# A change to a kernel

A Trainium2 kernel in Tile. Each change is traced through the code before it is run; then its result is given, and at the end why.

## The inputs

From the reference program:

~~~python
D_MODEL = 2048
BATCH = 1
SEQ = 256
DEPTH = 2
N_MIXERS = 2
N_MLA_LAYERS = (DEPTH + 1) // 2
N_SSM_LAYERS = DEPTH // 2
D_FF = 4 * D_MODEL
RMS_EPS = 1e-6
MLA_HEADS = 16
QK_NOPE_DIM = 128
QK_ROPE_DIM = 64
QK_HEAD_DIM = QK_NOPE_DIM + QK_ROPE_DIM
V_HEAD_DIM = 128
Q_LORA_RANK = 512
KV_LORA_RANK = 512
MLA_IN_DIM = Q_LORA_RANK + KV_LORA_RANK + QK_ROPE_DIM
ROPE_THETA = 10000.0
Q_BLOCK = 128
SSM_EXPAND = 2
SSM_D_INNER = SSM_EXPAND * D_MODEL
SSM_HEAD_DIM = 64
SSM_HEADS = SSM_D_INNER // SSM_HEAD_DIM
SSM_GROUPS = 8
SSM_HEADS_PER_GROUP = SSM_HEADS // SSM_GROUPS
SSM_STATE = 128
SSM_CONV_WIDTH = 4
SSM_CHUNK = 256
SSM_CONV_DIM = SSM_D_INNER + 2 * SSM_GROUPS * SSM_STATE
SSM_IN_DIM = SSM_D_INNER + SSM_CONV_DIM + SSM_HEADS
kernel_name = "hybrid_mla_mamba2_sqrelu_trunk"
~~~

The reference program's inputs, by name, type and shape:

~~~text
x: float32 [1, 256, 2048]
positions: int32 [1, 256]
mix_norm_g: float32 [2, 2048]
mlp_norm_g: float32 [2, 2048]
mlp_w_in: float32 [2, 2048, 8192]
mlp_w_out: float32 [2, 8192, 2048]
mla_w_in: float32 [1, 2048, 1088]
mla_q_norm_g: float32 [1, 512]
mla_w_uq: float32 [1, 512, 3072]
mla_kv_norm_g: float32 [1, 512]
mla_w_ukv: float32 [1, 512, 4096]
mla_qk_norm_q: float32 [1, 192]
mla_qk_norm_k: float32 [1, 192]
mla_w_o: float32 [1, 2048, 2048]
ssm_w_in: float32 [1, 2048, 10304]
ssm_conv_w: float32 [1, 4, 6144]
ssm_conv_b: float32 [1, 6144]
ssm_dt_bias: float32 [1, 64]
ssm_a_log: float32 [1, 64]
ssm_d: float32 [1, 64]
ssm_norm_g: float32 [1, 4096]
ssm_w_out: float32 [1, 4096, 2048]
~~~

## The kernel

This version passes the check below. Parts that the changes do not touch are left out, as marked.

~~~python
import math
from contextlib import ExitStack
import numpy as np
import concourse.bacc as bacc
import concourse.bass as bass
import concourse.tile as tile
from concourse import bass_utils, mybir
F32 = mybir.dt.float32
F32R = mybir.dt.float32r
I32 = mybir.dt.int32
AF = mybir.ActivationFunctionType
ALU = mybir.AluOpType
AX = mybir.AxisListType
PSUM = bass.MemoryType.PSUM
# ... lines 15 to 40 left out
class Unit:
    def __init__(self, key, nk, n, loads, make):
        self.key, self.nk, self.n, self.loads, self.make = key, nk, n, loads, make
class Load:
    def __init__(self, pool, src):
        self.pool, self.src, self.tile = pool, src, None
class Flow:
    def __init__(self, nc, pools, seq, ahead):
        self.nc, self.pools, self.ahead = nc, pools, ahead
        self.units = [u for entry in seq for u in entry(self)]
        self.loaded, self.done, self.at = 0, 0, 0
        self.split = {}
    def fetch(self, ld, cuts=None, beside=None):
        n = ld.src.shape[-1]
        ld.tile = self.pools[ld.pool].tile([P, 1024], F32, tag=ld.pool, name=f"w{ld.pool}{self.loaded}")
# ... lines 56 to 59 left out
    def load(self, upto, cuts=None, beside=None):
        while self.loaded < min(upto, len(self.units)):
# ... lines 62 to 64 left out
    def halves(self, raw, n, step=None):
        nc = self.nc
        h = self.pools["wh"].tile([P, 1024], F32R, tag="wh", name=f"wh{self.done}")
        lo = self.pools["wl"].tile([P, 1024], F32R, tag="wl", name=f"wl{self.done}")
# ... lines 69 to 73 left out
    def narrow_halves(self, raw):
        nc = self.nc
        out = []
        for q, p in enumerate(("wh", "wl")):
            t = self.pools[p].tile([P, 1024], F32R, tag=p, name=f"{p}{self.done}")
            v = t.rearrange("p (k r n) -> p k r n", r=2, n=64)
            w = raw.rearrange("p (k n) -> p k n", n=64)[:, 8 * q:8 * q + 8]
            nc.scalar.activation(v[:, :, 0], w, AF.Copy)
            nc.vector.tensor_tensor(v[:, :, 1], w, v[:, :, 0].bitcast(F32), ALU.subtract)
            out.append(t)
        return out
    def convert(self, upto):
        while self.done < min(upto, len(self.units)):
            self.load(self.done + 1)
            self.split[self.done] = self.units[self.done].make()
            self.done += 1
    def next(self, key):
        j, u = self.at, self.units[self.at]
        assert u.key == key, (u.key, key)
        self.load(j + 1 + self.ahead[0])
        self.convert(j + 1 + self.ahead[1])
        self.at += 1
        return u, self.split.pop(j)
    def more(self, key):
        return self.at < len(self.units) and self.units[self.at].key == key
    def piece(self, key):
        while True:
            u, (h, lo) = self.next(key)
            n = u.nk * u.n
            end = not self.more(key)
            yield (u.nk, h[:, :n].rearrange("p (k n) -> p k n", k=u.nk),
                   lo[:, :n].rearrange("p (k n) -> p k n", k=u.nk), end)
            if end:
                return
def classical(key, src, nk=4, n=512):
    def units(flow):
        out = []
        if n == 64:
            ld = Load("raw", src)
            return [Unit(key, nk, n, [ld], lambda: flow.narrow_halves(ld.tile))]
        for k in range(0, nk, 2):
            ld = Load("raw", src[:, k * n:(k + 2) * n])
            first = key == ("ain", "c", 0)
            out.append(Unit(key, 2, n, [ld], lambda ld=ld, f=first: flow.halves(ld.tile, 2 * n, 512 if f else None)))
        return out
    return units
def part(key, src):
    def units(flow):
        ld = Load("raw", src)
        return [Unit(key, 2, 512, [ld], lambda: flow.halves(ld.tile, 1024))]
    return units
def seven(layer, p, src):
    state = {}
    def quarter(d, i, j):
        return src[2 * i + d // 2, 2 * p + j][:, (d % 2) * 1024:(d % 2) * 1024 + 1024]
    def unit(flow, name, d):
        nc = flow.nc
        st = state.setdefault(d, {})
        add = lambda out, a, b: nc.vector.tensor_tensor(st[out].tile, st[a].tile, st[b].tile, ALU.add)
        halves = lambda q: flow.halves(st[q].tile, 1024)
        def make():
            if name == "N7":
                add("b22", "b12", "b22")
                out = halves("b22")
                if d in LATE5:
                    nc.gpsimd.dma_start(st["b12"].tile, quarter(d, 0, 0), accum_op=ALU.add)
                return out
            if name == "N5" and d not in LATE5:
                add("b12", "b11", "b12")
                return halves("b12")
            if name == "N6":
                add("b11", "b11", "b22")
                out = halves("b11")
                nc.gpsimd.dma_start(st["b11"].tile, quarter(d, 1, 0), accum_op=ALU.add)
                return out
            return halves({"M1": "b11", "N4": "b11", "N5": "b12"}.get(name, name))
        def load(k, pool, q):
            st[k] = Load(pool, quarter(d, *q))
            return st[k]
        loads = {"M1": lambda: [load("b11", "rx", (0, 0))],
                 "N7": lambda: [load("b12", B12, (0, 1)), load("b22", "raw", (1, 1))],
# ... lines 155 to 160 stand in the diff
        nc = self.nc
        pool = lambda name, bufs, **kw: ctx.enter_context(tc.tile_pool(name=name, bufs=bufs, **kw))
        self.c = pool("const", 1)
        self.st = pool("stat", 24)
        self.res = pool("res", 1)
        self.xtp = pool("xt", 8)
        self.k4 = pool("k4", 8)
        self.s2 = pool("s2", 8)
        self.gb = pool("gb", 2)
        self.wp = {"raw": pool("raw", 6), "wh": pool("wh", 4), "wl": pool("wl", 4)}
        self.queue, self.pump = [], None
        self.nsm = 0
        self.uid = 0
    def name(self, s):
        self.uid += 1
        return f"{s}_{self.uid}"
    def banks(self, ctx, *sizes):
        pools = [ctx.enter_context(self.tc.tile_pool(name=name, bufs=n, space=PSUM, reuse_waits="tile"))
                 for name, n in zip(("acc", "sm", "yp"), sizes)]
        self.acc, self.sm, self.yp = pools + pools[-1:] * (3 - len(pools))
    def ps(self, pool, name):
        return pool.tile([P, 512], F32, tag=pool.name, name=self.name(name))
    def later(self, n, fn):
        self.queue.append([n, fn])
    def tick(self):
        ready = []
        for e in self.queue:
            e[0] -= 1
        ready = [e for e in self.queue if e[0] < 0]
        self.queue = [e for e in self.queue if e[0] >= 0]
        for e in ready:
            e[1]()
        if self.pump:
            self.pump()
    def drain(self):
        while self.queue:
            self.tick()
    def stat(self, n):
        return self.st.tile([P, 16], F32, tag="st", name=self.name("st"))[:, :n]
    def scratch(self):
        return self.s2.tile([P, 512], F32, tag="s2", name=self.name("s2"))
    def acc_tile(self):
        return self.ps(self.acc, "acc")
    def bank(self, wide=True):
        if wide == "acc":
            return self.acc_tile()
        self.nsm += 1
        if wide and self.nsm % 2:
            return self.ps(self.yp, "yp")
        return self.ps(self.sm, "sm")
    def ktile(self, pool, dt=F32R):
        return pool.tile([P, 4, 256], dt, tag=pool.name, name=self.name(pool.name))
    def rsqrt(self, ssq, n, width, eps=EPS, scale=None):
        nc = self.nc
        r = self.stat(n)
        if width:
            ssq, v = self.stat(n), ssq
            nc.gpsimd.tensor_scalar(ssq, v, 1.0 / width, eps, ALU.mult, ALU.add)
        nc.gpsimd.tensor_tensor(r, ssq, self.mhalf[:, :n], ALU.pow)
        return r
    def square_sum(self, src, acc, scale=1.0):
        n = src.shape[-1]
        junk = self.scratch()
        self.nc.scalar.activation(junk[:, :n], src, AF.Square, scale=scale, accum_out=acc)
    def split_out(self, h, lo, src):
        self.nc.scalar.activation(h, src, AF.Copy)
        self.nc.vector.tensor_tensor(lo, src, h.bitcast(F32), ALU.subtract)
    def transposes(self, src, h, lo, t, wide=True):
        sl = slice(t * P, (t + 1) * P)
        self.transposed(src, h[:, :, sl], lo[:, :, sl], wide)
    def transposed(self, src, h, lo, wide=True):
        b = self.bank(wide)
        for j in range(4):
            self.nc.tensor.transpose(b[:, j * P:(j + 1) * P], src[:, j * P:(j + 1) * P], self.ident)
        self.split_out(h, lo, b.rearrange("p (k n) -> p k n", k=4))
    def block(self, keys, lhs, n=512, accs=None, first=True, last=True, mid=()):
        nc = self.nc
        if accs is None:
# ... lines 239 to 268 left out
    def narrow_block(self, key, tiles, then, lag=1):
        nc = self.nc
        w = [t.rearrange("p (k n) -> p k n", n=P) for t in self.flow.next(key)[1]]
        acc = self.bank(False)
        for kt in range(16):
            for i in range(2):
                nc.tensor.matmul(acc[:, :256], w[kt // 8][:, kt % 8], tiles[kt // 4][i][:, kt % 4],
                                 start=kt == 0 and i == 0, stop=kt == 15 and i == 1)
        s = self.scratch()
        nc.vector.tensor_copy(s[:, :256], acc[:, :256])
        def fold():
            b = self.bank(False)
# ... lines 281 to 286 left out
    def from_tiles(self, tiles, off=0):
# ... lines 288 to 298 left out
        t = self.gb.tile([P, 512], F32, tag="gb", name=self.name("gb"))
# ... lines 300 to 324 left out
    def set_rstd(self, ssq):
# ... lines 326 to 328 left out
        keep = self.rs_pool[self.phase % 2]
        self.phase += 1
        self.nc.gpsimd.tensor_copy(keep[:, 0:2], r)
        self.nc.gpsimd.tensor_scalar(keep[:, 2:4], r, 0.5, None, ALU.mult)
        self.rs = [keep[:, t:t + 1] for t in range(2)]
        self.rsh = [keep[:, 2 + t:3 + t] for t in range(2)]
# ... lines 335 to 338 left out
    def start(self, seq):
# ... lines 340 to 347 left out
        bank = self.ps(self.sm, "warmed")
        for _ in range(WARM):
            nc.tensor.matmul(bank, warm[:, :P], warm, start=True, stop=True)
# ... lines 351 to 395 left out
        for n, at in enumerate(X_AT):
            self.later(at, lambda n=n: stats(n))
    def mlp(self, layer, gain):
        with ExitStack() as ctx:
            self.banks(ctx, 4, 2, 2)
            mp = ctx.enter_context(self.tc.tile_pool(name="mlp", bufs=1, reuse_waits="tile"))
            for name, n in (("rx", 4), ("ry", 1)):
                self.flow.pools[name] = ctx.enter_context(self.tc.tile_pool(name=name, bufs=n, reuse_waits="tile"))
            self.flow.ahead = (4, 3)
            self.mlp_body(mp, layer, gain)
    def combinations(self, mp, xa):
        nc = self.nc
        f, S = {}, {}
        def whole(i, t):
            pool = "rx" if len(f) < 3 else "ry"
            f[i, t] = self.flow.pools[pool].tile([P, 1024], F32, tag=pool, name=self.name("xf"))
# ... lines 412 to 422 left out
        def one():
# ... lines 424 to 426 left out
            put("N5", a22, mp)
            f["s1"] = a22
        def two():
            put("N7", less(f[0, 1], f[0, 1], f[0, 0]), mp)
            put("N6", less(f[0, 0], f[0, 0], f["s1"]), mp)
# ... lines 432 to 436 left out
    def mlp_body(self, mp, layer, gain):
# ... lines 438 to 454 left out
        S, steps = self.combinations(mp, xa)
        S["M1"], S["N4"], S["M2"] = xa[0, 0], xa[1, 1], xa[1, 0]
        out, bank, v, count = {}, {}, {}, {}
        due = []
        at = [0.0, 0.0]
# ... lines 460 to 477 left out
        def after(name, p):
            if name == "M1":
                v["m1"] = self.scratch()
                nc.scalar.activation(v["m1"], bank["M1"], AF.Copy)
            elif name in ("N5", "N6"):
# ... lines 483 to 486 left out
                sub(w, bank["N6"], v["m1"])
                plus(c, bank["N5"], w)
                plus(w, bank["N7"], w)
                plus(e, bank["N7"], c)
                v["w"], v["c"] = w, c
                turn(relu_in_place(e, 1), p, 1, 1, TR[0])
            elif name == "N4":
                sub(v["w"], bank["N4"], v["w"])
                turn(relu_in_place(v["w"], 1), p, 0, 1, TR[1])
            elif name == "M2":
                plus(v["m1"], bank["M2"], v["m1"])
                turn(relu_in_place(v["m1"], 0), p, 0, 0, TR[2])
            elif name == "N3":
                plus(v["c"], bank["N3"], v["c"])
# ... lines 501 to 505 left out
        for tok in tokens:
            key = (tok[0], layer) + tok[1:]
            if tok[0] == "s":
# ... lines 509 to 512 left out
                if count.setdefault(name, 0) % 4 == 0:
                    pool = self.sm if name == "N7" else self.acc
                    bank[name] = pool.tile([P, 512], F32, tag=pool.name, name=self.name("st"))
                count[name] += 1
                self.products([bank[name]], key, lambda k, t: [x[:, k] for x in S[name]], d,
# ... lines 518 to 521 left out
            elif tok[0] == "c":
                _, p, j, o = tok
                if o == 0:
                    out["c"] = pair_of_banks(self.yp if j else self.acc)
# ... lines 526 to 534 left out
            else:
                _, p, nb, o = tok
                if o == 0:
                    out[nb] = pair_of_banks(self.yp)
# ... lines 539 to 551 left out
            accs = self.block(keys, lhs_u(7))
            if gain is not None:
                self.finalize(nb, accs)
            else:
                for t in range(2):
                    self.result(t, nb, slice(0, 512), accs[t])
        if gain is not None:
            self.boundary_end()
    def result(self, t, nb, cols, acc):
        x = self.x[t][nb][:, cols]
        self.nc.vector.tensor_tensor(x, acc[:, cols], x, ALU.add)
        self.nc.sync.dma_start(self.out[t * P:(t + 1) * P, nb * 512 + cols.start:nb * 512 + cols.stop], x)
    def last_block(self, keys, lhs):
        units = [(wh, wl) for key in keys for nk, wh, wl, end in self.flow.piece(key)]
        for t, cols in ((0, slice(0, 512)), (1, slice(0, 256)), (1, slice(256, 512))):
            acc = self.acc_tile()
            for i, (wh, wl) in enumerate(units):
                for q in range(2):
                    ah, al = lhs(2 * i + q, t)
                    for a, w in ((ah, wh), (al, wh), (ah, wl)):
                        self.nc.tensor.matmul(acc[:, cols], a, w[:, q, cols], start=i + q == 0 and w is wh and a is ah,
                                              stop=i == len(units) - 1 and q == 1 and w is wl)
            self.result(t, 3, cols, acc)
    def rope_tables(self, mp):
        nc = self.nc
        self.cc = mp.tile([P, 4, 64], F32, name="cc")
        self.ss = mp.tile([P, 4, 64], F32, name="ss")
        posf = self.stat(2)
        nc.vector.tensor_copy(posf, self.pos)
        ang = mp.tile([P, 2, 2, 32], F32, name="ang")
        inv = self.cst[:, C_INV:C_INV + 32]
        raw = mp.tile([P, 2, 32], F32, name="angr")
        for t in range(2):
            nc.vector.tensor_scalar(raw[:, t], inv, posf[:, t:t + 1], None, ALU.mult)
        hi = mp.tile([P, 2, 32], F32R, name="angh")
        nc.vector.tensor_copy(hi, raw)
        nc.vector.tensor_copy(ang[:, 0], hi.bitcast(F32))
        nc.vector.tensor_tensor(ang[:, 1], raw, hi.bitcast(F32), ALU.subtract)
        a2 = ang.rearrange("p a t f -> p (a t f)")
        tot = mp.tile([P, 128], F32, name="angs")
        pr = mp.tile([P, 128], F32, name="angp")
        rd = mp.tile([P, 128], F32, name="angq")
        def fraction(v, c=MAGIC):
            nc.vector.tensor_scalar(rd, v, c, c, ALU.add, ALU.subtract)
            nc.vector.tensor_tensor(v, v, rd, ALU.subtract)
        parts = inv_two_pi_parts()
        nc.vector.tensor_scalar(tot, a2, parts[4], None, ALU.mult)
        nc.vector.tensor_scalar(pr, a2, parts[3], None, ALU.mult)
        nc.vector.tensor_tensor(tot, tot, pr, ALU.add)
        for i in (2, 1, 0):
            nc.vector.tensor_scalar(pr, a2, parts[i], None, ALU.mult)
            if i == 0:
                fraction(pr, 2 * MAGIC)
            fraction(pr)
            nc.vector.tensor_tensor(tot, tot, pr, ALU.add)
        fraction(tot)
        f = tot[:, 0:64]
        nc.vector.tensor_tensor(f, tot[:, 0:64], tot[:, 64:128], ALU.add)
        nc.vector.tensor_scalar(rd[:, 0:64], f, MAGIC, MAGIC, ALU.add, ALU.subtract)
        nc.vector.tensor_tensor(f, f, rd[:, 0:64], ALU.subtract)
        nc.vector.tensor_scalar(f, f, 0.4999999, -0.4999999, ALU.min, ALU.max)
        self.later(3, lambda: self.rope_trig(mp, f, pr))
    def rope_trig(self, mp, f, pr):
        nc = self.nc
        sn = pr[:, 0:64]
        cs = pr[:, 64:128]
        with self.tc.issue_after(self.flow.last.ins):
            nc.scalar.activation(sn, f, AF.Sin, scale=2 * math.pi)
            nc.scalar.activation(cs, f, AF.Sin, scale=math.pi)
        nc.vector.tensor_tensor(cs, cs, cs, ALU.mult)
        nc.vector.tensor_scalar(cs, cs, -2.0, 1.0, ALU.mult, ALU.add)
        sn3 = sn.rearrange("p (t f) -> p t f", t=2)
        cs3 = cs.rearrange("p (t f) -> p t f", t=2)
        for h in range(2):
            cv = self.cc.rearrange("p (t h) f -> p t h f", t=2)[:, :, h, :]
            sv = self.ss.rearrange("p (t h) f -> p t h f", t=2)[:, :, h, :]
            nc.gpsimd.tensor_copy(cv[:, :, 0:32], cs3)
# ... lines 629 to 635 stand in the diff
        a = mp.tile([P, 4, 64], F32, tag="ropea", name=self.name("ra"), bufs=1).rearrange("p (t h) f -> p t h f", t=2)[:, :, 0:m]
        b = mp.tile([P, 4, 64], F32, tag="ropeb", name=self.name("rb"), bufs=1).rearrange("p (t h) f -> p t h f", t=2)[:, :, 0:m]
        nc.gpsimd.tensor_tensor(a, x, cc, ALU.mult)
        nc.gpsimd.tensor_tensor(b[:, :, :, 0:32], x[:, :, :, 32:64], ss[:, :, :, 0:32], ALU.mult)
        nc.gpsimd.tensor_tensor(b[:, :, :, 32:64], x[:, :, :, 0:32], ss[:, :, :, 32:64], ALU.mult)
        nc.gpsimd.tensor_tensor(x, a, b, ALU.add)
    def latent(self, accs, gain, tiles):
        nc = self.nc
        ssq = self.stat(2)
        for t in range(2):
            self.square_sum(accs[t], ssq[:, t:t + 1], scale=self.rs[t])
        r = self.rsqrt(ssq, 2, 512)
        r2 = self.stat(2)
        nc.vector.tensor_tensor(r2, r, self.rs_pool[(self.phase - 1) % 2][:, 0:2], ALU.mult)
        g = self.gain_tile(gain)
        fns = []
        for t in range(2):
            cn = self.scratch()
            nc.vector.scalar_tensor_tensor(cn, accs[t], r2[:, t:t + 1], g, ALU.mult, ALU.mult)
            fns.append(lambda t=t, cn=cn: self.transposes(cn, tiles[0], tiles[1], t))
        return fns
    def mla(self, gain):
        nc, d = self.nc, self.d
        with ExitStack() as ctx:
            mp = ctx.enter_context(self.tc.tile_pool(name="mla", bufs=1, reuse_waits="tile"))
            self.mla_body(mp, gain)
    def mla_body(self, mp, gain):
        nc, d = self.nc, self.d
        cq = [mp.tile([P, 4, 256], F32R, name=f"cq{i}") for i in range(2)]
        ckv = [mp.tile([P, 4, 256], F32R, name=f"ckv{i}") for i in range(2)]
        mask = mp.tile([P, 384], F32, name="mask")
        def setup():
            nc.gpsimd.memset(mask[:, P:256], 0.0)
            for o in (0, 256):
                nc.scalar.activation(mask[:, o:o + P], self.cst[:, C_MQ:C_MQ + P], AF.Copy)
            self.rope_tables(mp)
        self.later(2, setup)
        xT = self.from_tiles(self.xT)
        accs = self.block([("ain", "c", q) for q in range(4)], xT)
        for fn in self.latent(accs, d["kvg"], ckv):
            self.later(3, fn)
        accs = self.block([("ain", "q", q) for q in range(4)], xT)
        lat = self.latent(accs, d["qg"], cq)
        kro = mp.tile([P, 2, 64], F32, name="kro")
        krss = mp.tile([P, 4], F32, name="krss")
        kraw = mp.tile([P, 2, 64], F32, name="kraw")
        def k_rope(b):
            for t in range(2):
                nc.vector.tensor_scalar(kraw[:, t], b[:, t * 64:(t + 1) * 64], self.rs[t], None, ALU.mult)
                for h in range(2):
                    self.square_sum(kraw[:, t], krss[:, 2 * t + h:2 * t + h + 1], scale=HD ** -0.5)
                nc.vector.tensor_tensor(kro[:, t], kraw[:, t], self.cst[:, C_GK + 128:C_GK + 192], ALU.mult)
            nc.vector.tensor_scalar(krss, krss, EPS, None, ALU.add)
        self.narrow_block(("ain", "r", 0), self.xT, k_rope)
        gq = self.cst[:, C_GQ:C_GQ + HD]
        gk = self.cst[:, C_GK:C_GK + HD]
        cqT, ckvT = self.from_tiles([cq]), self.from_tiles([ckv])
        oT = [(self.ktile(self.k4), self.ktile(self.k4)) for _ in range(4)]
        U = [dict() for _ in range(UNITS)]
        def s0q(u):
            U[u]["q"] = self.block([("uq", u)], cqT, n=384)
        def q_stats(u):
            accs = U[u]["q"]
            ssq = self.stat(4)
            for t in range(2):
                for h in range(2):
                    self.square_sum(accs[t][:, h * HD:(h + 1) * HD], ssq[:, 2 * t + h:2 * t + h + 1])
            U[u]["qr"] = self.rsqrt(ssq, 4, HD)
        def q_norm(u):
            accs, r = U[u]["q"], U[u]["qr"]
            qn = mp.tile([P, 2, 2 * HD], F32, tag="qn", name=f"qn{u}", bufs=2)
            for turned in (True, False):
                for t in range(2):
                    for h in range(2):
                        o, i, n = (256 + h * 64, P, 64) if turned else (h * P, 0, P)
                        nc.vector.scalar_tensor_tensor(qn[:, t, o:o + n], accs[t][:, h * HD + i:h * HD + i + n],
                                                       r[:, 2 * t + h:2 * t + h + 1], gq[:, i:i + n], ALU.mult, ALU.mult)
                if turned:
                    self.rope(mp, qn[:, :, 256:384].rearrange("p t (h f) -> p t h f", h=2))
            U[u]["qn"] = qn
        def s0kv(u, mid=()):
            accs = self.block([("ukv", u)], ckvT, mid=mid)
            v = mp.tile([P, 2, 2, P], F32, tag="v", name=f"v{u}", bufs=3)
# ... lines 719 to 726 left out
        def k_norm(u):
            accs, r = U[u]["kv"], U[u]["kr"]
            kn = mp.tile([P, 2, 2 * HD], F32, tag="kn", name=f"kn{u}", bufs=2)
# ... lines 730 to 736 left out
        def s1(u, name):
            src = U[u][name + "n"]
            dst = self.ktile(self.xtp, F32)
            for i in range(2):
                b = self.bank()
# ... lines 742 to 747 left out
                v = b[:, :parts * 256].rearrange("p (k n) -> p k n", k=parts)
                if (i == 0) == (name == "q"):
                    nc.vector.tensor_copy(dst[:, 2 * i:2 * i + parts], v)
                else:
                    nc.scalar.activation(dst[:, 2 * i:2 * i + parts], v, AF.Copy)
            U[u][name + "T"] = dst
        def s2(u):
            qT, kT = U[u]["qT"], U[u]["kT"]
            p = self.ktile(self.xtp, F32).rearrange("p a b -> p (a b)")
            mx, nm, sm, rc = self.stat(4), self.stat(4), self.stat(4), self.stat(4)
            spans = ((0, P), (P, 384))
            parts = ((0, P), (P, 256))
            bs = [self.bank() for h in range(2)]
            for h in range(2):
                for o, n in parts:
                    nc.tensor.matmul(bs[h][:, o:o + n], qT[:, h, o:o + P], kT[:, h, :n], start=o == 0, stop=False,
                                     skip_group_check=o > 0)
            for o, n in parts:
                for h in range(2):
                    r = slice(64 * h, 64 * h + 64)
                    nc.tensor.matmul(bs[h][:, o:o + n], qT[r, 2, o:o + P], kT[r, 2, :n], start=False, stop=True,
                                     skip_group_check=o > 0)
            for h in range(2):
                b = bs[h]
                for i, (a, z) in enumerate(spans):
                    j = 2 * h + i
                    nc.vector.tensor_tensor_reduce(p[:, h * 384 + a:h * 384 + z], b[:, a:z], mask[:, a:z], 1.0, LEAST,
                                                   ALU.add, ALU.max, mx[:, j:j + 1])
                U[u]["nm"] = nc.vector.tensor_scalar(nm[:, 2 * h:2 * h + 2], mx[:, 2 * h:2 * h + 2], -SCALE, None, ALU.mult)
                for i, (a, z) in enumerate(spans):
                    j = 2 * h + i
                    v = p[:, h * 384 + a:h * 384 + z]
                    nc.scalar.activation(v, v, AF.Exp, bias=nm[:, j:j + 1], scale=SCALE, accum_out=sm[:, j:j + 1])
                nc.vector.reciprocal(rc[:, 2 * h:2 * h + 2], sm[:, 2 * h:2 * h + 2])
                for i, (a, z) in enumerate(spans):
                    j = 2 * h + i
                    nc.vector.tensor_scalar(p[:, h * 384 + a:h * 384 + z], p[:, h * 384 + a:h * 384 + z], rc[:, j:j + 1],
                                            None, ALU.mult)
            U[u]["p"] = p
        def s3(u):
            p = U[u]["p"]
            pT = self.ktile(self.xtp, F32).rearrange("p a b -> p (a b)")
            for h in range(2):
                b = self.bank()
                for i in range(3):
                    nc.tensor.transpose(b[:, i * P:(i + 1) * P], p[:, h * 384 + i * P:h * 384 + (i + 1) * P], self.ident)
                if h == 0:
                    nc.vector.tensor_copy(pT[:, 0:384], b[:, 0:384])
                else:
                    nc.scalar.activation(pT[:, 384:768], b[:, 0:384], AF.Copy)
            U[u]["pT"] = pT
        def s4(u):
            pT, v = U[u]["pT"], U[u]["v"]
            b = self.bank()
            for h in range(2):
                o = h * 256
                nc.tensor.matmul(b[:, o:o + 256], v[:, 0, h], pT[:, h * 384:h * 384 + 256], start=True, stop=False)
                nc.tensor.matmul(b[:, o + P:o + 256], v[:, 1, h], pT[:, h * 384 + 256:h * 384 + 384], start=False, stop=True)
            h, lo = oT[u // 2]
            k = (u % 2) * 2
            self.split_out(h[:, k:k + 2], lo[:, k:k + 2], b.rearrange("p (k n) -> p k n", k=2))
            U[u].clear()
        lhs = self.from_tiles(oT)
        wo = lambda nb, qs: [("wo", q, nb) for q in qs]
        def wob(nb, q, accs=None):
            return self.block(wo(nb, [q]), self.from_tiles(oT, 4 * q), accs=accs, first=q == 0, last=q == 3)
        s0kv(0, lat)
        self.rope(mp, kro.unsqueeze(2))
        s0q(0)
        q_stats(0)
        k_norm(0)
        s0q(1)
        q_norm(0)
        q_stats(1)
        s0kv(1)
        q_norm(1)
        k_norm(1)
        a0 = a1 = None
# ... lines 826 to 836 stand in the diff
                s4(u - 1)
            s2(u)
            if u + 2 < UNITS:
                with self.tc.issue_after(U[u]["nm"].ins):
                    q_norm(u + 2)
                s0kv(u + 2)
            elif u == UNITS - 2:
                wob(0, 1, a0)
# ... lines 845 to 850 stand in the diff
        wob(1, 1, a1)
        s4(UNITS - 1)
# ... lines 853 to 860 stand in the diff
    def ssm(self, gain):
        with ExitStack() as ctx:
            self.banks(ctx, 4, 4)
            sp = ctx.enter_context(self.tc.tile_pool(name="ssm", bufs=1, reuse_waits="tile"))
            dp = ctx.enter_context(self.tc.tile_pool(name="cum", bufs=1, space=bass.MemoryType.DRAM))
            self.ssm_body(sp, dp, gain)
    def ssm_body(self, sp, dp, gain):
        nc, d, cst = self.nc, self.d, self.cst
        lhs_x = self.from_tiles(self.xT)
        xT, rs = self.xT, self.rs
        dt = sp.tile([P, 2, 64], F32, name="dt")
        cumT = sp.tile([P, 2, 64], F32, name="cumT")
        edge = sp.tile([P, 2, 64], F32, name="edge")
        cumD = dp.tile([32, 2 * S], F32, name="cumD")
        cb, fm, xg, xd, yT, ws = {}, {}, {}, {}, {}, {}
        ready, gated = set(), set()
        cm, decayed, brought, asked, last, turn_of = {}, {}, {}, set(), [-99.0], [0]
        at, due = [0.0, 0.0], []
        count = [0]
        def when(us, fn):
            count[0] += 1
            due.append((at[0] + us, count[0], fn))
        def small(us, fn, gap=2.6):
            at[1] = max(at[0] + us, at[1] + gap)
            when(at[1] - at[0], fn)
        def move(us):
            at[0] += us
            while due and min(due)[0] <= at[0]:
                e = min(due)
                due.remove(e)
                e[2]()
        heads_of = lambda v: v.rearrange("p (h f) -> p h f", h=8)
        spread = lambda v, g: v[:, 8 * g:8 * g + 8].unsqueeze(2).to_broadcast([P, 8, 64])
        diagonal = lambda: cst[:, C_TRI:C_TRI + P]
        def evac(accs):
            ev = []
            for t in range(2):
                e = self.scratch()
                nc.scalar.activation(e, accs[t], AF.Copy, scale=rs[t])
                ev.append(e)
            return ev
        def conv(ev, ct, dst, after, lag=8):
            def half(j):
                b = self.ps(self.sm, "sm")
                for k in range(2):
                    for t in range(2):
                        o = k * 256 + t * P
                        nc.tensor.transpose(b[:, o:o + P], ev[t][:, (2 * j + k) * P:(2 * j + k + 1) * P], self.ident)
                at[0] += 0.45
                a = self.scratch()
                for k in range(2):
                    c = ct + 2 * j + k
                    wc = lambda i: cst[:, C_CW + 4 * c + i:C_CW + 4 * c + i + 1]
                    v, o = b[:, k * 256:(k + 1) * 256], a[:, k * 256:(k + 1) * 256]
                    nc.scalar.activation(o, v, AF.Identity, bias=cst[:, C_CB + c:C_CB + c + 1], scale=wc(3))
                    for i in (2, 1, 0):
                        m = 3 - i
                        nc.vector.scalar_tensor_tensor(o[:, m:256], v[:, 0:256 - m], wc(i), o[:, m:256], ALU.mult, ALU.add)
                nc.scalar.activation(dst(j, a), a, AF.Silu)
                if j:
                    after()
            small(lag, lambda: half(0))
            small(lag, lambda: half(1), 4.0)
        def bc_done(name, i, accs):
            t = self.ktile(self.k4, F32)
            fm[name, i] = t
            def after():
                if ("B", i) in fm and ("C", i) in fm and name == "C":
                    for g in range(4 * i, 4 * i + 4):
                        small(7, lambda g=g: cb_group(g))
            conv(evac(accs), (32 if name == "B" else 40) + 4 * i,
                 lambda j, a: t[:, 2 * j:2 * j + 2].rearrange("p a b -> p (a b)"), after, 8)
        def cb_group(g):
            B, C = fm["B", g // 4][:, g % 4], fm["C", g // 4][:, g % 4]
            b = self.ps(self.sm, "sm")
            nc.tensor.matmul(b[:, 0:256], B[:, 0:P], C, start=True, stop=True)
            nc.tensor.matmul(b[:, 256:384], B[:, P:256], C[:, P:256], start=True, stop=True)
            at[0] += 0.65
# ... lines 939 to 944 left out
        def dt_products():
            w = [t.rearrange("p (k n) -> p k n", n=P) for t in self.flow.next(("si", "dt", 0, 0))[1]]
            acc = self.ps(self.sm, "sm")
            for kt in range(16):
                for i in range(2):
                    nc.tensor.matmul(acc[:, :256], w[kt // 8][:, kt % 8], xT[kt // 4][i][:, kt % 4],
                                     start=kt == 0 and i == 0, stop=kt == 15 and i == 1)
            v = self.scratch()
            nc.vector.tensor_copy(v[:, :256], acc[:, :256])
            def fold():
                b = self.ps(self.sm, "sm")
# ... lines 956 to 960 left out
        def dt_chain(b):
# ... lines 962 to 986 left out
            keep = self.scratch()
            cum = keep[:64, 0:256]
            def cums():
                b = self.ps(self.sm, "sm")
# ... lines 991 to 997 left out
            def back():
                b = self.ps(self.sm, "sm")
# ... lines 1000 to 1012 left out
        def x_done(g, accs):
# ... lines 1014 to 1019 left out
            def back(t):
                b = self.ps(self.sm, "sm")
# ... lines 1022 to 1025 left out
                x = sp.tile([P, 512], F32, tag="xtm", name=f"xtm{g}_{t}", bufs=XTM)
                nc.scalar.activation(x, b, AF.Copy)
                w = sp.tile([P, 512], F32, tag="xd", name=f"xd{g}_{t}", bufs=XD)
# ... lines 1029 to 1038 left out
            def across(xw):
                b = self.ps(self.sm, "sm")
# ... lines 1041 to 1049 left out
        def decay_begin(g):
            if g >= GROUPS:
                return
            cm[g] = sp.tile([P, 8, 2, P], F32, tag="cm", name=f"cm{g}", bufs=2)
# ... lines 1054 to 1081 left out
        def product(g):
            y = [self.ps(self.yp, "y") for t in range(2)]
# ... lines 1084 to 1104 left out
        def gate(g):
# ... lines 1106 to 1117 left out
            def turn(t):
                sl = slice(t * P, (t + 1) * P)
                b = self.ps(self.sm, "sm")
# ... lines 1121 to 1153 left out
        while due:
# ... lines 1155 to 1191 left out
def merged(p, blocks):
# ... lines 1193 to 1208 left out
        return True
    while main or late or second or units:
        op = next((q for q in (late, main, second) if q and ready(*q[0])), None)
        filler = t >= rest and len(units) > (4 if p == 7 and op else 0)
        if filler and (op is None or work > t * ve / pe - 2):
            b, o = units.pop(0)
            out.append(b + (o,))
            t, work = t + 2.72, work + 1.22
            if not units or units[0][0] != b:
                rest, work = t + (PAUSE if b[0] == "o" else 10), work + 1.37
        else:
            if op is None:
                op = late or second
            n, d = op.pop(0)
            out.append(("s", p, n, d))
            t, work = t + 1.36, work + (1.22 if n == "N5" and d in LATE5 else vector.get(n, 2.44))
            done[n, d] = t
            if n in ("N5", "N6") and d == 3 and {("N5", 3), ("N6", 3)} <= set(done):
                work += 2.73
            elif d == 3 and n in ("N4", "M2", "N3"):
                work += 0.68
    return out
def plan():
    out = [("c", 0, 0, o) for o in range(8)]
    for p in range(1, 8):
        first = [(("o", p - 2, 3), 4)] if p > 1 else [(("c", 0, 1), 8)]
        out += merged(p, first + [(("o", p - 1, nb), 4) for nb in range(4 if p == 7 else 3)])
    return out
def sequence(d):
    seq = []
    add = lambda *a: seq.append(classical(*a))
    for j, name in ((1, "c"), (0, "q")):
        for q in range(4):
            add(("ain", name, q), d["ain"][q, j])
    add(("ain", "r", 0), d["ainr"], 16, 64)
    uq = lambda u: add(("uq", u), d["uq"][u], 4, 384)
    ukv = lambda u: add(("ukv", u), d["ukv"][u])
    wo = lambda nb, qs: [add(("wo", q, nb), d["wo"][q, nb]) for q in qs]
    ukv(0)
    uq(0), uq(1)
    ukv(1)
    for u in range(2, UNITS):
        uq(u)
        ukv(u)
    wo(0, (0, 1, 2)), wo(1, (0, 1, 2))
    wo(0, (3,)), wo(1, (3,))
    wo(2, range(4)), wo(3, range(4))
    def mlp(i):
        mi, mo = d[f"mi{i}"], d[f"mo{i}"]
        unit = [seven(i, p, mi) for p in range(8)]
        for tok in plan():
            if tok[0] == "s":
                seq.append(lambda flow, t=tok: [unit[t[1]](flow, *t[2:])])
            else:
                kind, p, j, o = tok
                src = mi[o // 2, 2 * p + j] if kind == "c" else mo[2 * p + o // 2, j]
                seq.append(part((kind, i) + tok[1:], src[:, (o % 2) * 1024:(o % 2) * 1024 + 1024]))
        for nb in range(4):
            for q in range(2):
                add(("mo", i, 7, nb, q), mo[14 + q, nb])
    mlp(0)
    col = lambda name, i: {"z": 0, "x": 8, "B": 16, "C": 18}[name] + i
    so = lambda k, nb: add(("so", k, nb), d["so"][k, nb])
    for tok in ssm_plan():
        if tok[0] == "dt":
            add(("si", "dt", 0, 0), d["sidt"], 16, 64)
        else:
            kind, name, i, o = tok
            src = d["so"][2 * name + o // 2, i] if kind == "o" else d["si"][o // 2, col(name, i)]
            seq.append(part((("so",) if kind == "o" else ("si",)) + (name, i, o), src[:, (o % 2) * 1024:(o % 2) * 1024 + 1024]))
    for pair in ((0, 1), (2, 3)):
        for k in (6, 7):
            for nb in pair:
                so(k, nb)
    mlp(1)
    return seq
def trunk(tc, d, out):
    with ExitStack() as ctx:
# ... lines 1287 to 1293 stand in the diff
        k.ssm(d["g"][2])
        k.mlp(1, None)
        k.drain()
def pieces(w, n=512):
    K, N = w.shape
    return np.ascontiguousarray(w.reshape(K // 512, 4, P, N // n, n).transpose(0, 3, 2, 1, 4)).reshape(K // 512, N // n, P, 4 * n)
def narrow(w):
    return np.ascontiguousarray(w.reshape(16, P, 64).transpose(1, 0, 2)).reshape(P, 1024)
def rows(v, n):
    return np.ascontiguousarray(np.broadcast_to(v.reshape(-1, 1, n), (v.size // n, P, n)))
def kernel(x, positions, mix_norm_g, mlp_norm_g, mlp_w_in, mlp_w_out,
           mla_w_in, mla_q_norm_g, mla_w_uq, mla_kv_norm_g, mla_w_ukv,
           mla_qk_norm_q, mla_qk_norm_k, mla_w_o,
           ssm_w_in, ssm_conv_w, ssm_conv_b, ssm_dt_bias, ssm_a_log, ssm_d,
           ssm_norm_g, ssm_w_out):
    f = lambda a: np.asarray(a)
    x = f(x).reshape(S, D)
    a = {}
    a["x"] = np.ascontiguousarray(x)
    a["xT"] = np.ascontiguousarray(x.T.reshape(4, 4, P, S).transpose(0, 2, 1, 3))
    a["pos"] = np.ascontiguousarray(f(positions).reshape(2, P).T)
    mi, wi = f(mla_w_in)[0], f(ssm_w_in)[0]
    a["ain"] = pieces(mi[:, :1024])
    a["ainr"] = narrow(mi[:, 1024:])
    a["uq"] = pieces(f(mla_w_uq)[0], 384)[0]
    kv = f(mla_w_ukv)[0].reshape(512, UNITS, 2, 2, P).transpose(0, 1, 3, 2, 4).reshape(512, 4096)
    a["ukv"] = pieces(kv)[0]
    a["wo"] = pieces(f(mla_w_o)[0])
    for i in range(2):
        a[f"mi{i}"] = pieces(f(mlp_w_in)[i])
        a[f"mo{i}"] = pieces(f(mlp_w_out)[i])
    a["si"] = pieces(wi[:, :10240])
    a["sidt"] = narrow(wi[:, 10240:])
    a["so"] = pieces(f(ssm_w_out)[0])
    a["g"] = np.stack([rows(f(mlp_norm_g)[0], 512), rows(f(mix_norm_g)[1], 512), rows(f(mlp_norm_g)[1], 512)])
    a["qg"] = rows(f(mla_q_norm_g)[0], 512)[0]
    a["kvg"] = rows(f(mla_kv_norm_g)[0], 512)[0]
    a["sng"] = rows(f(ssm_norm_g)[0], 512)
    one = np.ones((P, P), np.float32)
    upper = np.triu(one, 1)
    sel = np.concatenate([np.eye(64, dtype=np.float32)] * 2, 0)
    inv = (10000.0 ** (-np.arange(0, 64, 2, dtype=np.float64) / 64)).astype(np.float32)
    rep = lambda v: np.broadcast_to(f(v).reshape(1, -1), (P, f(v).size))
    cw = f(ssm_conv_w)[0].reshape(4, 48, P).transpose(2, 1, 0).reshape(P, 192)
    a["cst"] = np.ascontiguousarray(np.concatenate([
        np.eye(P, dtype=np.float32), f(mix_norm_g)[0].reshape(16, P).T, rep(f(mla_qk_norm_q)[0]), rep(f(mla_qk_norm_k)[0]),
        upper * np.float32(NEG), np.triu(one), sel, rep(inv), rep(f(ssm_dt_bias)[0]),
        rep(f(ssm_a_log)[0]), cw, f(ssm_conv_b)[0].reshape(48, P).T, rep(f(ssm_d)[0])], axis=1, dtype=np.float32))
    assert a["cst"].shape[1] == C_END
    nc = bacc.Bacc("TRN2", target_bir_lowering=False, num_devices=1, dynamic_dma_scratch_size=4096)
    d = {k: nc.dram_tensor(k, v.shape, I32 if k == "pos" else F32, kind="ExternalInput").ap() for k, v in a.items()}
    out = nc.dram_tensor("out", (S, D), F32, kind="ExternalOutput").ap()
    with tile.TileContext(nc) as tc:
        trunk(tc, d, out)
    res = bass_utils.run_bass_kernel_spmd(nc, [a], core_ids=[0])
    return res.results[0]["out"].reshape(1, S, D)
~~~

## The check

Each version is built for the chip and then run in the instruction-level simulator with its race detector on. The run must end, and the outputs must be finite and agree with the reference within bounds. A version can fail by a data race, a semaphore race, a deadlock, NaN or inf, wrong values, a read of memory that it has not written, or a refusal by the build. The simulator fills memory that was never written with NaN and refuses most reads of bytes that still belong to an earlier tile. Tile gives a tile its slot at its first write; tiles of one tag take their slots in the order in which the code first writes them, while other ready work may be reordered; a deadlock over slots is found when the kernel is built.

## Change 1, to the kernel above

~~~diff
--- before.py
+++ after.py
@@ -155,6 +155,17 @@
                  "M2": lambda: [load("M2", "raw", (1, 0))], "N3": lambda: [load("N3", "raw", (1, 1))]}
         return Unit(("s", layer, p, name, d), 2, 512, loads.get(name, list)(), make)
     return unit
+class Ring:
+    name = "bank"
+    def __init__(self, pools):
+        self.pools, self.n, self.kept = pools, 0, []
+    def tile(self, *a, **kw):
+        while self.n % len(self.pools) in self.kept:
+            self.n += 1
+        self.n += 1
+        return self.pools[(self.n - 1) % len(self.pools)].tile(*a, **kw)
+    def keep(self):
+        self.kept += [(self.n - i) % len(self.pools) for i in (1, 2)]
 class Trunk:
     def __init__(self, tc, ctx, d, out):
         self.tc, self.nc, self.d, self.out = tc, tc.nc, d, out
@@ -629,7 +640,7 @@
             nc.gpsimd.tensor_copy(cv[:, :, 32:64], cs3)
             nc.gpsimd.tensor_copy(sv[:, :, 32:64], sn3)
             nc.gpsimd.tensor_scalar(sv[:, :, 0:32], sn3, -1.0, None, ALU.mult)
-    def rope(self, mp, x, eng=None):
+    def rope(self, mp, x):
         nc = self.nc
         m = x.shape[2]
         cc, ss = (v.rearrange("p (t h) f -> p t h f", t=2)[:, :, 0:m] for v in (self.cc, self.ss))
@@ -826,11 +837,14 @@
         for u in range(UNITS):
             s1(u, "q")
             s1(u, "k")
+            if u == 0:
+                self.acc.n += 4
             if u + 2 < UNITS:
                 s0q(u + 2)
                 q_stats(u + 2)
             elif u == UNITS - 2:
                 a0 = wob(0, 0)
+                self.acc.keep()
             else:
                 wob(0, 2, a0)
             if u:
@@ -845,6 +859,7 @@
             else:
                 self.boundary_begin(gain, True)
                 a1 = wob(1, 0)
+                self.acc.keep()
             s3(u)
             if u + 2 < UNITS:
                 k_norm(u + 2)
@@ -853,8 +868,10 @@
         wob(1, 2, a1)
         wob(0, 3, a0)
         self.finalize(0, a0)
+        del self.acc.kept[:2]
         wob(1, 3, a1)
         self.finalize(1, a1)
+        self.acc.kept.clear()
         for nb in (2, 3):
             self.finalize(nb, self.block(wo(nb, range(4)), lhs))
         self.boundary_end()
@@ -1287,7 +1304,8 @@
         ctx.enter_context(tc.manual_schedule(engines={mybir.EngineType.PE}))
         k = Trunk(tc, ctx, d, out)
         with ExitStack() as front:
-            k.banks(front, 8)
+            ring = Ring([front.enter_context(tc.tile_pool(name=f"bank{i}", bufs=1, space=PSUM, reuse_waits="tile")) for i in range(8)])
+            k.acc = k.sm = k.yp = ring
             k.start(sequence(d))
             k.mla(d["g"][0])
         k.mlp(0, d["g"][1])
~~~

### Trace

1. The hunks in order.
 - New class `Ring`, with `name = "bank"`, a counter `n`, a list `kept`, and the methods `tile` and `keep`. It picks one of eight PSUM pools.
 - `rope` loses its `eng` parameter.
 - At `u == 0`, after both `s1` calls, `self.acc.n += 4`.
 - After `a0 = wob(0, 0)`, `self.acc.keep()`.
 - After `a1 = wob(1, 0)`, `self.acc.keep()`.
 - After `self.finalize(0, a0)`, `del self.acc.kept[:2]`. After `self.finalize(1, a1)`, `self.acc.kept.clear()`.
 - `k.banks(front, 8)`, one pool of eight slots, becomes eight pools of `bufs=1`. All of `acc`, `sm` and `yp` are the ring.

2. Space and interface. Each tile is `[P, 512]` F32, which is 2 KiB or one bank, so eight pools of one make 8 banks, the whole PSUM. `ps` calls `pool.tile([P, 512], F32, tag=pool.name, ...)`. `Ring.name` supplies the tag, and `tile` forwards every argument. The method `name` of `Trunk` is a different object. `acc_tile` and `bank` go through `ps`, as does `warmed`. The direct `pool.tile` calls on `self.acc` stand in `mlp_body`, after `mlp` has called `self.banks(ctx, 4, 2, 2)`, so they see real pools.

3. `rope`. The printed body names only `nc.gpsimd`, and the printed callers, `self.rope(mp, qn[...]...)` and `self.rope(mp, kro.unsqueeze(2))`, pass two arguments. No `eng` remains in use there. Lines 730 to 736 are left out and could hold another call; nothing printed points to one.

4. What the ring changes. The old pool gave any free slot; now the n-th tile must take bank n mod 8. PE keeps code order (`manual_schedule(engines={mybir.EngineType.PE})`). Does a PE write ever wait for a bank whose old tile is still needed by a later PE instruction? That would be a deadlock. A bank held only for ACT or DVE reads that need no later PE work merely delays PE. With PE kept in code order by `manual_schedule`, a blocked PE write blocks all PE work behind it.

5. The opening, with ring positions counted from `warmed` = 0. The left-out lines 351 to 395 and the start of `block` may add tiles; two accumulators per block is taken from `accs[t]` for t in 0, 1. Accumulators c take 1,2; q take 3,4; the c transposes take 5,6; narrow takes 7. Then kv0 takes 0,1 and the two `lat` transposes 2,3. Bank 3 held q's `accs[0]`, read by `square_sum` and `scalar_tensor_tensor`, both emitted inside `latent` before these transposes. Those reads need `rs` and `r2`, not later PE work. No cycle appears.

6. Loop entry, recounted with kv0 = 0,1, `lat` = 2,3, q0 = 4,5, q1 = 6,7, kv1 = 0,1. The write of kv1 waits for `k_norm(0)`, which is emitted earlier. At u = 0, `s1` "q" takes 2,3 and "k" takes 4,5, giving n = 14. `n += 4` gives 18, so q2 takes 2,3. Those banks hold `s1(0, "q")` tiles, whose copies into `dst` are already emitted. Jumping over 6,7,0,1 leaves older tiles there longer; it frees nothing early, because every bank is still its own pool with its own release. Next `s2(0)` takes 4,5, kv2 takes 6,7 (q1, read by `q_norm(1)`), and `s3(0)` takes 0,1 (kv1, read by `k_norm(1)`).

7. A middle trip, u from 1 to 5. Tiles in order: `s1` q at 0,1, `s1` k at 2,3, q(u+2) at 4,5, `s4` at 6, `s2` at 7,8, kv at 9,10, `s3` at 11,12; 13 in all.
 - Position 12 meets q's bank 4. Its reader `q_norm(u+2)` stands before `s3` in the code and is tied by `issue_after(U[u]["nm"].ins)`. `nm` needs the `s2(u)` matmuls, which stand ahead of `s3` on PE. The wait points backwards.
 - Position 5's bank returns at 13, the next `s1` "q". The same reader closes it.
 - kv at 9,10 returns at 17,18, the next `s0q` (after u = 5, `wob(0, 0)`), after `k_norm(u+2)`.
 - `s2` at 7,8 returns at 15,16 (`s1` k), after the `tensor_tensor_reduce` reads.
 No accumulator is met while its matmuls are open.

8. Long-lived pair a0, with UNITS = 8 (16 heads, two per unit). At u = 6 `wob(0, 0)` takes relative banks 0,1 and n = 2. `keep` takes (n-1) % 8 = 1 and (n-2) % 8 = 0. Could a deferred function allocate inside that block and shift the last two? The printed `later` calls in `mla` (setup, latent transposes, trig) have lags of at most 3 and were queued far earlier. The inside of `block` is left out.

9. Does a1 straddle the kept pair? With {0,1} skipped: `s4(5)` 2; `s2(6)` 3,4; `s3(6)` 5,6; `s1(7, "q")` 7,2; `s1(7, "k")` 3,4; `s4(6)` 5; `s2(7)` 6,7; a1 then skips 0,1 and takes 2,3. The counter ends at 4 mod 8, so `keep` records 3 and 2. Had an odd number of tiles come between, a1 could have held 7 and 2, and `keep` would have recorded 1. The printed count gives 13 tiles, which over six free banks lands exactly on 2,3. This rests on `boundary_begin` allocating no bank; its body is left out.

10. Wraps while the pairs are held. `s3(6)` at 5,6 and `s1(7, "q")` at 7,2 reuse banks of `s2(5)`, kv7, `s3(5)` and `s4(5)`, all with readers emitted before and needing no later PE work. After a1, `s3(7)` takes 4,5 and `s4(7)` takes 6. Two to four banks are always free of the kept set, so the `while` in `tile` ends.

11. Release. `wob(0, 3, a0)` closes a0, `finalize(0, a0)` is emitted, and then `del kept[:2]` drops the first pair recorded, which is a0's. Deferred transposes may then take 7,0; bank 0 waits for finalize's reads, which follow matmuls already issued. `kept.clear()` stands after `finalize(1, a1)`. For nb = 2 the accumulators take 1,2 and two transposes take 3,4; nb = 3 takes 5,6. No wrap of eight occurs inside one block on this count.

12. PSUM bits and collisions. Each tile still owns a whole bank, so `first_mm` clears only its own bank, and two live tiles never share one. The Trainium skill states that collisions go by bank and quadrant; the release waits of each one-slot pool order the successive owners. The flags are untouched.

13. Weighing. The riskiest new access is the first write into a1's banks and the later ring picks around the two held pairs, where a wrong `keep` would deadlock the build. The count in step 9 places a1 on 2,3 and `keep` records exactly 2,3. The remaining doubt is bank use inside unprinted `block` and `boundary_begin`. The forecast is that the version runs and agrees with the reference.

Verdict before the run: it passes the check (chance of passing: 86 in 100).

### Result

The version passed the check.

## Why change 1 passed

A near version deadlocked:

~~~text
DeadlockException: Deadlock detected!
Tile gb_392_2842 (needed by I-2843, InstDMACopy from kernel.py::307) is waiting for a slot of tag 'gb' of pool 'gb' (bufs=2); all of that tag's slots are held by gb_372_2604, gb_383_2670.
Tile wh57_2385 (needed by I-2387, InstActivation from kernel.py::71) is waiting for a slot of tag 'wh' of pool 'wh' (bufs=4); all of that tag's slots are held by wh53_2242, wh54_2298, wh55_2316, wh56_2367.
Tile sm_353_2350 (needed by I-2351, InstMatmult from kernel.py::754) is waiting for a slot of tag 'bank' of pool 'bank0' (bufs=1); all of that tag's slots are held by acc_338_2220.
[cut]
~~~

From that version to this one:

~~~diff
--- before.py
+++ after.py
@@ -159,8 +159,12 @@
     name = "bank"
     def __init__(self, pools):
-        self.pools, self.n = pools, 0
+        self.pools, self.n, self.kept = pools, 0, []
     def tile(self, *a, **kw):
+        while self.n % len(self.pools) in self.kept:
+            self.n += 1
         self.n += 1
         return self.pools[(self.n - 1) % len(self.pools)].tile(*a, **kw)
+    def keep(self):
+        self.kept += [(self.n - i) % len(self.pools) for i in (1, 2)]
 class Trunk:
     def __init__(self, tc, ctx, d, out):
@@ -841,4 +845,5 @@
             elif u == UNITS - 2:
                 a0 = wob(0, 0)
+                self.acc.keep()
             else:
                 wob(0, 2, a0)
@@ -855,4 +860,5 @@
                 self.boundary_begin(gain, True)
                 a1 = wob(1, 0)
+                self.acc.keep()
             s3(u)
             if u + 2 < UNITS:
@@ -863,6 +869,8 @@
         wob(0, 3, a0)
         self.finalize(0, a0)
+        del self.acc.kept[:2]
         wob(1, 3, a1)
         self.finalize(1, a1)
+        self.acc.kept.clear()
         for nb in (2, 3):
             self.finalize(nb, self.block(wo(nb, range(4)), lhs))
~~~

The most exposed place is the a0 pair. `a0 = wob(0, 0)` opens two accumulators at u = 6, and their last matmuls come only with `wob(0, 3, a0)`, after the loop. PE runs in code order, so no bank pick in between may land on them.

In the near version the ring simply advanced. After a0 come `s4(5)` one tile, `s2(6)` two, `s3(6)` two, then `s1(7, "q")`. Its second tile is the eighth after a0's first and gets the same bank.

The message shows this: `sm_353_2350`, from a matmult, waits for `bank0`, held by `acc_338_2220`. Counting names from 338 (two accumulators, one, seven for `s2`, three for `s3`, three for `s1`) ends at 353. So 338 is very likely a0's first tile. That transpose blocks the later a0 matmuls that bank 0's release needs. The `gb` and `wh` waits are likely consequences.

Here `self.acc.keep()` records both banks, and `while self.n % len(self.pools) in self.kept` steps past them. The a1 pair is kept likewise; whether it would fail without that is not run. `del self.acc.kept[:2]` and `kept.clear()` stand after each `finalize`. The deciding rule, in-order PE plus one-slot pools, comes from the code and the message.

On a chip. No chip run of this version is shown, and a pass in the simulator leaves that open.

The trace in hindsight. The forecast was right; steps 4, 8 and 9 decided it.

- Step 6, "kv0 = 0,1": the count from there leaves out the tile of the narrow block's deferred fold, which comes after `lat` and before q0; with it the printed count puts a0 on 0,1, as `bank0` suggests; without it a0 would be on 7,0.
- Step 9, "13 tiles": its own list sums to 12, which is what brings six free banks round to 2,3.
- Step 10, "banks of s2(5), kv7, s3(5)": banks 5, 6 and 7 last held the `s1(6)` tiles; only bank 2 was `s4(5)`.
- Step 10, "Two to four banks": six or four stay free.

Steps 3, 5, 8, 9 and 11 rested partly on left-out lines. The pass settles the doubts about `block` and `boundary_begin` causing a deadlock here.

To carry over. When a free-slot PSUM pool becomes a fixed ring and PE keeps code order, count the picks made while each accumulator is open, and check that skipping and release cover exactly its banks until its last matmul and reader are issued.
